# A change to a kernel

A Trainium2 kernel in raw Bass. Each change is traced through the code before it is run; then its result is given, and at the end why.

## The inputs

From the reference program:

~~~python
D_MODEL = 1024
BATCH = 1
SEQ = 256
DEPTH = 1
N_HEADS = 8
QK_NOPE_DIM = 64
QK_ROPE_DIM = 32
V_HEAD_DIM = 64
Q_LORA_RANK = 384
KV_LORA_RANK = 256
ROPE_BASE = 10000.0
Q_BLOCK = 128
QK_DIM = QK_NOPE_DIM + QK_ROPE_DIM
ATTN_WIDTH = N_HEADS * V_HEAD_DIM
CONV_CHANNELS = 512
CONV_KERNEL = 31
N_GROUPS = 4
EXPERTS_PER_GROUP = 8
TOP_K_IN_GROUP = 2
D_EXPERT = 128
EPS = 1e-6
SPLIT_POINTS = tuple(int(v) for v in np.cumsum([Q_LORA_RANK, KV_LORA_RANK, QK_ROPE_DIM, 2 * CONV_CHANNELS]))
IN_COLS = Q_LORA_RANK + KV_LORA_RANK + QK_ROPE_DIM + 2 * CONV_CHANNELS + 2 * D_MODEL
DEPTH_2 = 2
CHUNK = 64
N_MIXERS = 2
GDN_QK_HEADS = 8
GDN_V_HEADS = 16
GDN_HEAD_DIM = 128
GDN_QK_WIDTH = GDN_QK_HEADS * GDN_HEAD_DIM
GDN_V_WIDTH = GDN_V_HEADS * GDN_HEAD_DIM
GDN_CONV_CH = 2 * GDN_QK_WIDTH + GDN_V_WIDTH
GDN_IN_WIDTH = GDN_CONV_CH + GDN_V_WIDTH + 2 * GDN_V_HEADS
CONV_WIDTH = 4
FOX_HEADS = 16
FOX_HEAD_DIM = 64
FOX_WIDTH = FOX_HEADS * FOX_HEAD_DIM
def setup_inputs(seed=0):
    out = dict(first_inputs(seed))
    for name, value in second_inputs(seed + 1).items():
        if name != "x":
            out[name + "_2"] = value
    return out
def setup_inputs(seed=0):
    import zlib
    import numpy as np
    out = dict(_drawn_inputs(seed))
    spreads = {}
    factors = {'ada_b': 3.096,
     'norm1_g': 8.0,
     'norm2_g': 5.966,
     'q_norm_g': 8.0,
     'kv_norm_g': 8.0,
     'conv_b': 8.0,
     'conv_ln_g': 8.0,
     'conv_ln_b': 8.0,
     'router_group_b': 8.0,
     'router_expert_b': 8.0,
     'final_norm_g': 2.706,
     'ada_b_2': 3.192,
     'a_norm_w_2': 3.118,
     'b_qn_w_2': 8.0,
     'b_kn_w_2': 8.0,
     'b_f_bias_2': 27.64}
    for name, (base, spread) in spreads.items():
        noise = np.random.default_rng([zlib.crc32(name.encode()), seed]).standard_normal(out[name].shape)
        drawn = base * np.exp(spread * noise) if base else spread * noise
        out[name] = __import__('jax').numpy.asarray(drawn.astype(out[name].dtype))
    for name, factor in factors.items():
        out[name] = (out[name] * factor).astype(out[name].dtype)
    return out
~~~

## The kernel

This version passes the check below. Parts that the changes do not touch are left out, as marked.

~~~python
from contextlib import ExitStack
import numpy as np
import concourse.bass as bass
from concourse import mybir
F32 = mybir.dt.float32
F32R = mybir.dt.float32r
I32 = mybir.dt.int32
ALU = mybir.AluOpType
ACT = mybir.ActivationFunctionType
AXX = mybir.AxisListType.X
T = 256
D = 1024
EPS = 1e-6
RING = 20480
LATE = 8192
NLOAD = 8
BIG = 1.0e30
NEG = -3.0e38
CONSTS = ("ident", "ones", "blkU", "blk1", "triU", "sel0", "sel1", "big", "m0", "m1", "m2", "m3", "m4", "m5",
          "m0T", "fox", "perm")
CIDX = {n: i * 128 for i, n in enumerate(CONSTS)}
NCONST = 128 * len(CONSTS) + 1
VECS = [("c", 8), ("c_2", 8), ("ada_b", 48), ("ada_b_2", 48), ("norm1_g", 8), ("norm2_g", 8), ("q_norm_g", 3),
        ("kv_norm_g", 2), ("conv_w", 124), ("conv_b", 4), ("conv_ln_g", 4), ("conv_ln_b", 4), ("final_norm_g", 8),
        ("norm_w_2", 16), ("a_conv_w_2", 128), ("a_norm_w_2", 1), ("b_qn_w_2", 1), ("b_kn_w_2", 1),
        ("final_norm_w_2", 8), ("freq", 1)]
VIDX = {}
_n = 0
for _name, _k in VECS:
    VIDX[_name] = _n
    _n += _k
NVEC = _n
ROWS = [("router_group_b", 4), ("router_expert_b", 32), ("a_A_log_2", 16), ("a_dt_bias_2", 16), ("b_f_bias_2", 16)]
RIDX = {}
_n = 0
for _name, _k in ROWS:
    RIDX[_name] = _n
    _n += _k
NROW = _n
def chunks():
    out = []
    def add(name, src, rows, *cols):
        out.append((name, src, rows, cols))
    def ada(a, b):
        for j in range(a, b):
            add(f"ada{j}", "ada_w", (0, D), (512 * j, 512 * j + 512))
    def ada2(layer, a, b):
        for j in range(a, b):
            add(f"ada2_{layer}_{j}", f"ada_w_2.{layer}", (0, D), (512 * j, 512 * j + 512))
    ada(0, 4)
    add("cv0", "w_in", (0, D), (672, 928), (1184, 1440))
    add("cv1", "w_in", (0, D), (928, 1184), (1440, 1696))
    add("in0", "w_in", (0, D), (0, 512))
    add("in1", "w_in", (0, D), (512, 672))
    add("gt0", "w_in", (0, D), (1696, 2208))
    add("uq", "w_uq", (0, 384), (0, 768))
    add("ukv", "w_ukv", (0, 256), (0, 1024))
    for j in range(6):
        ada(4 + j, 5 + j)
        if j % 2 and j < 6:
            add(f"gt{j // 2 + 1}", "w_in", (0, D), (1696 + 512 * (j // 2 + 1), 2208 + 512 * (j // 2 + 1)))
    add("wo", "w_o_attn", (0, 512), (0, 1024))
    add("wco", "w_conv_out", (0, 512), (0, 1024))
    add("wout0", "w_out", (0, D), (0, 512))
    add("wout1", "w_out", (0, D), (512, 1024))
    rest = [(0, j) for j in range(10, 12)] + [(1, j) for j in range(12)]
    for e in range(32):
        add(f"ex{e}", f"expert.{e}", None, (0, 3072))
        if e == 0:
            add("rt", "router", (0, D), (0, 36))
        if e % 2 == 1 and rest:
            layer, j = rest.pop(0)
            if layer == 0:
                ada(j, j + 1)
            else:
                ada2(j // 6, j % 6, j % 6 + 1)
    def halves(name, src, c0, c1):
        for x, c in (("a", c0), ("b", c1)):
            add(name + x, src, (0, D), (c, c + 256))
    for g in range(4):
        halves(f"gqk{g}", "a_w_in_2", 256 * g, 1024 + 256 * g)
        if g == 0:
            add("ba", "a_w_in_2", (0, D), (6144, 6176))
        halves(f"gv{g}", "a_w_in_2", 2048 + 512 * g, 2304 + 512 * g)
        halves(f"gz{g}", "a_w_in_2", 4096 + 512 * g, 4352 + 512 * g)
    for i in range(8):
        add(f"ao{i}", "a_w_out_2", (256 * i, 256 * i + 256), (0, 1024))
    for g in range(4):
        halves(f"fqk{g}", "b_w_in_2", 256 * g, 1024 + 256 * g)
        if g == 0:
            add("ff", "b_w_in_2", (0, D), (4096, 4112))
        halves(f"fvz{g}", "b_w_in_2", 2048 + 256 * g, 3072 + 256 * g)
    for i in range(4):
        add(f"bo{i}", "b_w_out_2", (256 * i, 256 * i + 256), (0, 1024))
    return out
def sizes():
    at, out = 0, {}
    for name, _, rows, cols in chunks():
        n = sum(b - a for a, b in cols) * ((rows[1] - rows[0]) // 128 if rows else 1)
        out[name] = (at, n)
        at += 128 * n
    return out, at
class Work:
    def __init__(self, nc, ctx):
        self.nc, self.ctx = nc, ctx
        self.q = {e: [] for e in ("pe", "act", "dve", "pool", "sp")}
        self.sem = {}
        self.count = {}
        self.seen = {e: {} for e in self.q}
    def counter(self, key):
        if key not in self.sem:
            self.sem[key] = self.ctx.enter_context(self.nc.semaphore(f"s_{key}"))
            self.count[key] = 0
        return self.sem[key]
    def put(self, eng, waits, fn, key=None, by=1):
        key = key or eng
        sem = self.counter(key)
        need = {}
        stack = [waits]
        while stack:
            w = stack.pop()
            if w is None:
                continue
            if isinstance(w, list):
                stack.extend(w)
            else:
                need[w[0]] = max(need.get(w[0], 0), w[1])
        ws = []
        for k, v in need.items():
            if k == "pe" and eng == "pe":
                continue
            if self.seen[eng].get(k, 0) < v:
                self.seen[eng][k] = v
                ws.append((self.sem[k], v))
        self.count[key] += by
        self.q[eng].append((ws, fn, sem, by))
        return (key, self.count[key])
    def now(self, *engs):
        return [(e, self.count[e]) for e in engs if self.count.get(e)]
    def run(self, eng, e):
        for ws, fn, sem, by in self.q[eng]:
            for s, v in ws:
                e.wait_ge(s, v)
            fn(e).then_inc(sem, by)
def build_program(nc, ins, out):
    ctx = ExitStack()
    with ctx:
        W = Work(nc, ctx)
        for k in ("pe", "act", "dve", "pool"):
            W.counter(k)
        def sb(name, shape, dt=F32):
            return ctx.enter_context(nc.sbuf_tensor(name, shape, dt))
        cst = sb("cst", [128, NCONST])
        vec = sb("vec", [128, NVEC])
        row = sb("row", [128, NROW])
        xT = sb("xT", [128, 8, T])
        hT = sb("hT", [128, 8, T])
        adaT = sb("adaT", [128, 48])
        ada2T = sb("ada2T", [128, 48])
        cact = sb("cact", [128, 16])
        modA = sb("modA", [128, 8])
        rstd = sb("rstd", [128, 2, T])
        small = sb("small", [128, 1024])
        tmpb = sb("tmpb", [128, 512])
        tmpc = sb("tmpc", [128, 512])
        sqn = sb("sqn", [128, 512])
        with ExitStack() as part:
            ring = part.enter_context(nc.sbuf_tensor("ring", [128, RING], F32))
        sb("ring_start", [128, LATE])
        xH2 = sb("xH2", [128, 8, T], F32R)
        xL2 = sb("xL2", [128, 8, T], F32R)
        wH2 = sb("wH2", [128, 2, 2048], F32R)
        wL2 = sb("wL2", [128, 2, 2048], F32R)
        with ExitStack() as part:
            def sb1(name, shape, dt=F32):
                return part.enter_context(nc.sbuf_tensor(name, shape, dt))
            arena = sb1("arena", [128, 17408])
            St = sb1("St", [128, 4, 4, 128])
            vnw = sb1("vnw", [128, 2, 4, 128])
            Ein = sb1("Ein", [128, 4, 2, 128])
            sz = sb1("sz", [128, 4, 256])
        with ExitStack() as part:
            sb1("below", [128, 3072])
            hidH = sb1("hidH", [128, 2, T], F32R)
            xH = sb1("xH", [128, 8, T], F32R)
            upH = sb1("upH", [128, 2, 2048], F32R)
            upL = sb1("upL", [128, 2, 2048], F32R)
            dnH = sb1("dnH", [128, 2, 1024], F32R)
            dnL = sb1("dnL", [128, 2, 1024], F32R)
            xL = sb1("xL", [128, 8, T], F32R)
            hidL = sb1("hidL", [128, 2, T], F32R)
            cTH = sb1("cTH", [32, T], F32R)
            cTL = sb1("cTL", [32, T], F32R)
            eyeR = sb1("eyeR", [32, 32], F32R)
        accs = [sz[:, 2 * i:2 * i + 2, :].rearrange("p i n -> p (i n)") for i in range(2)]
        banks = [ctx.enter_context(nc.psum_tensor(f"bank{i}", [128, 512], F32)) for i in range(8)]
        def C(name, p=128, n=128):
            return cst[0:p, CIDX[name]:CIDX[name] + n]
        def vcol(name, j=0, n=1):
            return vec[:, VIDX[name] + j:VIDX[name] + j + n]
        def tt(eng, o, a, b, op, w):
            return W.put(eng, w, lambda e: e.tensor_tensor(o, a, b, op))
        def stt(o, a, s, b, op0, op1, w):
            return W.put("dve", w, lambda e: e.scalar_tensor_tensor(o, a, s, b, op0, op1))
        def ts(eng, o, a, s1, s2, op0, op1, w):
            if op1 is None:
                return W.put(eng, w, lambda e: e.tensor_scalar(o, a, s1, None, op0))
            return W.put(eng, w, lambda e: e.tensor_scalar(o, a, s1, s2, op0, op1))
        def act(o, a, func, w, scale=1.0, bias=0.0, accum=None):
            if accum is not None:
                return W.put("act", w, lambda e: e.activation(o, a, func, scale=scale, bias=bias, accum_out=accum))
            return W.put("act", w, lambda e: e.activation(o, a, func, scale=scale, bias=bias))
        def cp(eng, o, a, w):
            if eng == "act":
                return W.put("act", w, lambda e: e.activation(o, a, ACT.Copy))
            return W.put(eng, w, lambda e: e.tensor_copy(o, a))
        def red(o, a, op, w):
            return W.put("dve", w, lambda e: e.tensor_reduce(o, a, AXX, op))
        def rcp(o, a, w):
            return W.put("dve", w, lambda e: e.reciprocal(o, a))
        def mms(lst, w):
            def fn(e):
                last = None
                for o, l, r, s, p in lst:
                    last = e.matmul(o, l, r, start=s, stop=p, skip_group_check=True)
                return last
            return W.put("pe", w, fn)
        def trs(lst, w):
            def fn(e):
                last = None
                for o, a in lst:
                    n = a.shape[0]
                    last = e.transpose(o, a, cst[0:n, CIDX["ident"]:CIDX["ident"] + n])
                return last
            return W.put("pe", w, fn)
        free = [(i, []) for i in range(8)]
        def take():
            i, w = free.pop(0)
            return i, w
        def give(i, *toks):
            free.append((i, list(toks)))
        place, total = sizes()
        order = [c[0] for c in chunks()]
        loaded = {}
        released = {}
        state = {"n": 0}
        spot, at = {}, 0
        for name in order:
            k = place[name][1]
            if at + k > (LATE if order.index(name) >= order.index("gqk0a") else RING):
                at = 0
            spot[name] = (at, at + k)
            at += k
        def before(n):
            lo, hi = spot[order[n]]
            out_ = [order[n - NLOAD]] if n >= NLOAD else []
            for m in range(n - 1, max(-1, n - 40), -1):
                a0, a1 = spot[order[m]]
                if a0 < hi and lo < a1:
                    out_.append(order[m])
                    if a0 <= lo:
                        break
            return out_
        def issue():
            n = state["n"]
            name = order[n]
            off, k = place[name]
            dst = ring[:, spot[name][0]:spot[name][1]]
            src = ins["wts"][off:off + 128 * k].rearrange("(p n) -> p n", n=k)
            loaded[name] = W.put("sp", [released[m] for m in before(n)], lambda e: e.dma_start(dst, src),
                                 key=f"ld{n % NLOAD}", by=16)
            state["n"] = n + 1
        def fill(upto=10 ** 6):
            while state["n"] < min(len(order), upto) and all(m in released for m in before(state["n"])):
                issue()
        def chunk(name, kt):
            fill()
            assert name in loaded, name
            ap = ring[:, spot[name][0]:spot[name][1]].rearrange("p (k n) -> p k n", k=kt)
            return ap, loaded[name]
        def done(name, tok):
            released[name] = tok
            fill()
        t_vec = W.put("sp", [], lambda e: e.dma_start(vec[:, :], ins["vec"]), key="lvec", by=16)
        posb = small[:, 0:256].bitcast(I32)
        posc = small[:, 256:258].bitcast(I32)
        t_pos = W.put("act", [], lambda e: e.dma_start(posb, ins["pos"].broadcast_to([128, T])), key="lpos", by=16)
        t_posc = W.put("act", [], lambda e: e.dma_start(posc, ins["posc"]), key="lposc", by=16)
        fill(2)
        t_cst = W.put("sp", [], lambda e: e.dma_start(cst[:, :], ins["cst"]), key="lcst", by=16)
        t_x = W.put("sp", [], lambda e: e.dma_start(xT[:, :, :], ins["xT"]), key="lx", by=16)
        t_row = W.put("act", [], lambda e: e.dma_start(row[:, :], ins["row"].broadcast_to([128, NROW])), key="lrow", by=16)
        fill()
        def silu_c():
            a = act(cact[:, 0:8], vcol("c", 0, 8), ACT.Silu, [t_vec])
            return act(cact[:, 8:16], vcol("c_2", 0, 8), ACT.Silu, [t_vec, a])
        t_c = silu_c()
        acc_free = [None, None]
        closes = [[], []]
        def close_ada(stage=None):
            for i in ((0, 1) if stage is None else (stage,)):
                while closes[i]:
                    closes[i].pop(0)()
        acc_n = [0]
        def ada_gen(name, dst, bias, c0, out):
            ap, tl = chunk(name, 8)
            s = acc_n[0] % 2
            acc_n[0] += 1
            acc = accs[s]
            for k in range(8):
                if k == 2:
                    close_ada(0)
                if k == 6:
                    close_ada(1)
                w_ = [tl, t_c, acc_free[s]]
                if k == 0:
                    t = ts("dve", acc, ap[:, 0, :], cact[:, c0:c0 + 1], None, ALU.mult, None, w_)
                else:
                    t = stt(acc, ap[:, k, :], cact[:, c0 + k:c0 + k + 1], acc, ALU.mult, ALU.add, [t])
                if k % 2 and k < 7:
                    yield
            done(name, t)
            def columns():
                b, wb = take()
                t2 = mms([(banks[b][:, n:n + 1], acc[:, 128 * n:128 * n + 128], C("ones", 128, 1), True, True)
                          for n in range(4)], [t, wb, t_cst])
                acc_free[s] = t2
                def close():
                    t3 = tt("dve", dst, banks[b][:, 0:4], bias, ALU.add, [t2, t_vec])
                    give(b, t3)
                    out.append(t3)
                closes[1].append(close)
            closes[0].append(columns)
            yield
        def ada1(j, out):
            return ada_gen(f"ada{j}", adaT[:, 4 * j:4 * j + 4], vcol("ada_b", 4 * j, 4), 0, out)
        def ada2(i, out):
            return ada_gen(f"ada2_{i // 6}_{i % 6}", ada2T[:, 4 * i:4 * i + 4], vcol("ada_b_2", 4 * i, 4), 8, out)
        def stat(sq, n, width, w, lhs=None):
            b, wb = take()
            l = C("ones") if lhs is None else lhs
            t = mms([(banks[b][:, 0:width], l, sq(i), i == 0, i == n - 1) for i in range(n)], [wb, t_cst] + w)
            return b, t
        def root(o, p, scale, w):
            t = act(o, p, ACT.Ln, w, scale=scale, bias=epsc)
            return t, act(o, o, ACT.Exp, [t], scale=-0.5)
        epsc = cst[:, NCONST - 1:NCONST]
        class Stats:
            def __init__(self, gcol=None, at=0, w=None):
                self.g, self.w = gcol, w
                self.sq = arena[:, at:at + 2048].rearrange("p (k t) -> p k t", k=8)
                self.b, self.wb = take()
                self.pend, self.n, self.last = [], 0, None
                self.free = {}
            def square(self, k, w):
                t = [act(self.sq[:, k % 4, :], xT[:, k, :], ACT.Square, [w, self.free.get(k % 4), t_sq[0], self.w])]
                if self.g is not None:
                    t.append(act(self.sq[:, 4 + k % 4, :], xT[:, k, :], ACT.Square, [w], scale=self.g(k)))
                self.pend.append((k, t))
            def mm(self):
                k, t = self.pend.pop(0)
                p = banks[self.b]
                n = self.n
                lst = [(p[:, 0:256], C("ones"), self.sq[:, k % 4, :], n == 0, n == 7)]
                if self.g is not None:
                    lst.append((p[:, 256:512], C("ones"), self.sq[:, 4 + k % 4, :], False, n == 7))
                self.last = mms(lst, [t, self.wb, t_cst])
                self.free[k % 4] = self.last
                self.n += 1
            def run(self, gen, lag=2):
                for _ in gen:
                    while len(self.pend) > lag:
                        self.mm()
                while self.pend:
                    self.mm()
                assert self.n == 8
        t_sq = [None]
        def modulate(r, A, B, w, wfree, o, wx):
            out_t = []
            for k in range(8):
                t3 = stt(o[:, k, :], xT[:, k, :], A(k), r, ALU.mult, ALU.mult, [w, wfree, wx[k]])
                if B is not None:
                    t3 = act(o[:, k, :], o[:, k, :], ACT.Identity, [t3], bias=B(k))
                out_t.append(t3)
            return out_t
        def modulate2(r, A, B, w, wfree, wx, oh, ol, wo):
            out_h, out_x = [], []
            for k in range(8):
                y = stt(hT[:, k, :], xT[:, k, :], A(k), r, ALU.mult, ALU.mult, [w, wfree, wx[k]])
                a = act(oh[:, k, :], hT[:, k, :], ACT.Identity, [y, wo], bias=B(k))
                l = stt(ol[:, k, :], hT[:, k, :], B(k), oh[:, k, :].bitcast(F32), ALU.add, ALU.subtract, [a, wo])
                out_x.append(l)
                out_h.append(ts("pool", hT[:, k, :], hT[:, k, :], B(k), None, ALU.add, None, [l]))
            return out_h, out_x
        def norm_mod2(S_, A, B, wx, wA, wfree, oh, ol, wo):
            t1, t2 = root(rstd[:, 0, :], banks[S_.b][:, 0:T], 1.0 / D, [S_.last, wfree])
            give(S_.b, t1)
            t_sq[0] = S_.last
            return modulate2(rstd[:, 0, :], A, B, [t2, wA], wfree, wx, oh, ol, wo)
        def norm_mod(S_, A, B, wx, wA, wfree, o=None):
            o = hT if o is None else o
            t1, t2 = root(rstd[:, 0, :], banks[S_.b][:, 0:T], 1.0 / D, [S_.last, wfree])
            give(S_.b, t1)
            t_sq[0] = S_.last
            return modulate(rstd[:, 0, :], A, B, [t2, wA], wfree, o, wx)
        def tile_mm(p, lhs, rhs, kt, w, each_k=None):
            if each_k is None:
                return mms([(p, lhs(k), rhs(k), k == 0, k == kt - 1) for k in range(kt)], w)
            for k in range(kt):
                t = mms([(p, lhs(k), rhs(k), k == 0, k == kt - 1)], [w, each_k[k]])
            return t
        def linear(name, kt, rhs, wr, tiles, sink, rows=128, each_k=None):
            ap, tl = chunk(name, kt)
            n = 0
            while n < len(tiles):
                b, wb = take()
                toks = []
                for s in range(min(2, len(tiles) - n)):
                    c0 = tiles[n + s]
                    p = banks[b][0:rows, 256 * s:256 * s + 256]
                    t = tile_mm(p, lambda k: ap[:, k, c0:c0 + rows], rhs, kt, [tl, wb] + wr, each_k)
                    each_k = None
                    if n + s == len(tiles) - 1:
                        done(name, t)
                    toks.append((n + s, p, t))
                    yield
                done_t = [toks[-1][2]]
                for j, p, _ in toks:
                    done_t = [sink(j, p, done_t), toks[-1][2]]
                give(b, *done_t)
                n += len(toks)
        def each(gen):
            for _ in gen:
                pass
        def weave(main, *others):
            acc = [0.0] * len(others)
            for n_ in main:
                for i, (g, r) in enumerate(others):
                    acc[i] += r * (1 if n_ is None else n_)
                    while acc[i] >= 1:
                        acc[i] -= 1
                        next(g, None)
        H = lambda k: hT[:, k, :]
        def high(o, x, w):
            return act(o, x, ACT.Copy, w)
        def low(eng, o, x, h, w):
            return tt(eng, o, x, h.bitcast(F32), ALU.subtract, w)
        def three(p, wh_, wl_, xh, xl, start, stop):
            return [(p, wh_, xh, start, False), (p, wl_, xh, False, False), (p, wh_, xl, False, stop)]
        late = [n for n in order[order.index("gqk0a"):] if n not in ("ba", "ff")]
        split, used = {}, {}
        late_w = []
        def splitter():
            for i, name in enumerate(late):
                ap, tl_ = chunk(name, 1)
                split[name] = []
                w = [used[late[i - 2]]] if i >= 2 else late_w
                for q in range(4):
                    c = slice(512 * q, 512 * q + 512)
                    if name[0] in "fab" and q == 0:
                        a = cp("dve", wH2[:, i % 2, c], ap[:, 0, c], [tl_, w])
                    else:
                        a = high(wH2[:, i % 2, c], ap[:, 0, c], [tl_, w])
                    eng = "dve" if (q == 3 and name[0] == "f") or (q % 2 and name[0] in "ab") or (q == 3 and i < 2) else "pool"
                    split[name].append(low(eng, wL2[:, i % 2, c], ap[:, 0, c], wH2[:, i % 2, c], [a]))
                    if q == 3:
                        done(name, list(split[name]))
                    yield
        spg = splitter()
        def ahead(name, n):
            i = late.index(name) + 1
            for _ in range(n):
                if i < len(late) and len(split.get(late[i], ())) < 4:
                    next(spg)
        def parts(name, kt):
            while len(split.get(name, ())) < 4:
                next(spg)
            s_ = late.index(name) % 2
            v = lambda x: x[:, s_, :].rearrange("p (k n) -> p k n", k=kt)
            return v(wH2), v(wL2), split[name]
        def split_x(src, w, engs=("dve", "pool"), at=0):
            out_ = []
            for k in range(src.shape[1]):
                wk = [w[k] if isinstance(w, list) and len(w) == src.shape[1] else w, x_free]
                a = high(xH2[:, at + k, :], src[:, k, :], wk)
                out_.append(low(engs[k % 2], xL2[:, at + k, :], src[:, k, :], xH2[:, at + k, :], [a]))
            return out_
# ... lines 488 to 557 left out
        def chain(*gens):
            for g_ in gens:
                yield from g_
        def partial(name, kts, src, w, yb, first, last, sink=None):
            ap, tl = chunk(name, len(kts))
            for n in range(8):
                p = banks[yb[n // 2][0]][:, 256 * (n % 2):256 * (n % 2) + 256]
                t = mms([(p, ap[:, i, 128 * n:128 * n + 128], src(k), first and i == 0 and n % 2 == 0,
                          last and i == len(kts) - 1) for i, k in enumerate(kts)], [tl, w, yb[n // 2][1]])
                if n == 7:
                    done(name, t)
                if last and n % 2:
                    a = sink(n - 1, banks[yb[n // 2][0]][:, 0:256], t)
                    give(yb[n // 2][0], sink(n, p, [t, a]))
                yield
        A = arena
# ... lines 574 to 597 left out
        MAGIC = 12582912.0
        C1, C2, C3 = 6.28125, 0.0019350051879882812, 3.01991604e-07
        ang2 = hT[64:96, 1, :]
        def reduced(shift, o, w):
            r = hT[64:96, 2, :]
            t = ts("dve", kk_, ang, 1.0 / (2 * np.pi), shift / (2 * np.pi), ALU.mult, ALU.add, w)
            t = ts("dve", kk_, kk_, MAGIC, None, ALU.add, None, [t])
            t = ts("dve", kk_, kk_, -MAGIC, None, ALU.add, None, [t])
            t = stt(r, kk_, -C1, ang, ALU.mult, ALU.add, [t])
            t = stt(r, kk_, -C2, r, ALU.mult, ALU.add, [t])
            t = stt(r, kk_, -C3, r, ALU.mult, ALU.add, [t])
            t = ts("dve", r, r, float(shift), 3.1415925, ALU.add, ALU.min, [t])
            t = ts("dve", r, r, -3.1415925, None, ALU.max, None, [t])
            return act(o, r, ACT.Sin, [t])
# ... lines 612 to 629 left out
        tmk = [cp("pool", m1k[:, q, :], gat[:, q, :], [tmk, W.now("pe")]) for q in range(2)]
        tz = W.put("pool", [], lambda e: e.memset(ub[:, :, 0:30], 0.0))
        tu = {}
        def conv_in(half):
# ... lines 634 to 664 left out
        def conv():
            for k in range(31):
                for n in range(4):
                    wcol = vcol("conv_w", 31 * n + k)
                    src = ub[:, n, k:k + 256]
                    if k == 0:
                        tconv[n] = ts("dve", cacc[:, n, :], src, wcol, vcol("conv_b", n), ALU.mult, ALU.add, [tu[n], tz])
                    else:
                        tconv[n] = stt(cacc[:, n, :], src, wcol, cacc[:, n, :], ALU.mult, ALU.add, [tconv[n]])
                yield
# ... lines 675 to 678 left out
        def taps(n):
            for _ in range(n):
                next(gc_, None)
        tl = {}
        def sink_in0(j, p, t):
            dst = qlat[:, j, :] if j < 3 else kvl[:, 0, :]
            tl[j] = cp("act" if j % 2 else "dve", dst, p, [t])
            return tl[j]
        for _ in linear("in0", 8, H, [th], [0, 128, 256, 384], sink_in0):
            taps(2)
        def sink_in1(j, p, t):
            if j == 0:
                tl[4] = cp("dve", kvl[:, 1, :], p, [t])
                return tl[4]
            tl[5] = cp("act", krp[0:96, :], p[0:96, :], [t])
            return tl[5]
# ... lines 695 to 704 left out
        def gates():
            for j in range(4):
                def sink(i, p, t, j=j):
                    tg[4 * j + i] = cp("dve" if i % 2 else "act", gat[:, 4 * j + i, :], p, [t, t_lat[0]])
                    return tg[4 * j + i]
                yield from linear(f"gt{j}", 8, H, [th], [0, 128, 256, 384], sink)
# ... lines 711 to 772 left out
        t3 = tt("dve", krp[64:96, :], krp[64:96, :], sc3[64:96, 0, :], ALU.add, [t1, t2])
        tkr = W.put("pool", [t3], lambda e: e.tensor_copy(
            kT[64:96, :, :], krp[64:96, :].rearrange("p (o t) -> p o t", o=1).broadcast_to([32, 8, 256])))
        prev = [t3]
# ... lines 777 to 794 left out
        def attention1(h):
# ... lines 796 to 804 left out
            for q in range(2):
                o, i0, i1, ac = s_[:, q, :], banks[b][:, 256 * q:256 * q + 256], m1k[:, q, :], st[:, q:q + 1]
                m.append(W.put("dve", [t, old("e"), tmk, W1], lambda e, o=o, i0=i0, i1=i1, ac=ac: e.tensor_tensor_reduce(
                    o, i0, i1, SC1, NEG, ALU.add, ALU.max, ac)))
            give(b, *m)
# ... lines 810 to 859 left out
        def sink_wo(j, p, t):
            y1[j] = tt("dve", gat[:, j, :], p, gat[:, j, :], ALU.mult, [t, tgs])
            return y1[j]
        each(linear("wo", 4, lambda k: oT1[:, k, :], [[to1[h] for h in range(8)]], [128 * i for i in range(8)], sink_wo))
        y2 = {}
        def sink_wco(j, p, t):
            a = tt("dve", gat[:, 8 + j, :], p, gat[:, 8 + j, :], ALU.mult, [t, tgs])
            y2[j] = tt("pool", yc[:, j, :], gat[:, j, :], gat[:, 8 + j, :], ALU.add, [a, y1[j], wy])
            return a
# ... lines 869 to 872 left out
        def add_x(col, tg_):
            def sink_at(base):
                def sink(j, p, t):
                    n = base + j
                    tx[n] = stt(xT[:, n, :], p, col(n), xT[:, n, :], ALU.mult, ALU.add, [t, tg_, tx.get(n)])
                    if stats:
                        stats[0].square(n, tx[n])
                    return tx[n]
                return sink
            return sink_at
# ... lines 883 to 885 left out
        def split_up(e):
            ap, tl_ = chunk(f"ex{e}", 1)
            a = high(upH[:, e % 2, :], ap[:, 0, 0:2048], [tl_, t_up.get(e - 2), w_w])
            tsu[e] = [low("pool", upL[:, e % 2, 1024 * i:1024 * i + 1024], ap[:, 0, 1024 * i:1024 * i + 1024],
                          upH[:, e % 2, 1024 * i:1024 * i + 1024], [a]) for i in range(2)]
        def split_down(e):
            ap, tl_ = chunk(f"ex{e}", 1)
            a = high(dnH[:, e % 2, :], ap[:, 0, 2048:3072], [tl_, t_dn.get(e - 2), w_w])
            tsd[e] = low("dve", dnL[:, e % 2, :], ap[:, 0, 2048:3072], dnH[:, e % 2, :], [a])
            done(f"ex{e}", [tsu[e], tsd[e]])
# ... lines 896 to 910 left out
        def up_mm(e, each_k=None):
            gl_ = upL[:, e % 2, :].rearrange("p (w k n) -> p w k n", w=2, k=8)
            gh_ = upH[:, e % 2, :].rearrange("p (w k n) -> p w k n", w=2, k=8)
            b, wb = take()
            for w_ in range(2):
                p = banks[b][:, 256 * w_:256 * w_ + 256]
                for k in range(8):
                    t = mms(three(p, gh_[:, w_, k, :], gl_[:, w_, k, :], xH[:, k, :], xL[:, k, :], k == 0, k == 7),
                            [tsu[e][w_], wb, txs[k]])
            t_up[e] = t
            return b, t
# ... lines 922 to 936 left out
        def down(e):
            lst = []
            for n in range(8):
                lst += three(banks[yb[n // 2][0]][:, 256 * (n % 2):256 * (n % 2) + 256], dnH[:, e % 2, 128 * n:128 * n + 128],
                             dnL[:, e % 2, 128 * n:128 * n + 128], hidH[:, e % 2, :], hidL[:, e % 2, :],
                             e == 0 and n % 2 == 0, e == 31)
            t = mms(lst, [thid[e], tsd[e], [w for _, w in yb] if e == 0 else None])
            hidr[e % 2] = t_dn[e] = t
            return t
# ... lines 946 to 948 left out
                for w_ in range(2):
                    sl = slice(1024 * w_ + 128 * k, 1024 * w_ + 128 * k + 128)
                    t = mms(three(banks[bs[e][0]][:, 256 * w_:256 * w_ + 256], upH[:, e, sl], upL[:, e, sl], xH[:, k, :],
                                  xL[:, k, :], k == 0 and w_ == 0, k == 7), [tsu[e], bs[e][1], txs[k]])
                t_up[e] = t
        pend = {e: (bs[e][0], t) for e in range(2)}
        split_down(0)
        ap, tlr = chunk("rt", 8)
        b, wb = take()
        lst = [(banks[b][:, 36 * q:36 * q + 36], hT[:, k, 128 * q:128 * q + 128], ap[:, k, :], k == 0, k == 7)
               for q in range(2) for k in range(8)]
        t = mms(lst, [tlr, wb, th])
        done("rt", t)
        split_up(2)
        split_down(1)
        pend[2] = up_mm(2)
        R = small
        wR = W.now("act", "pool")
        lg = R[:, 0:72].rearrange("p (q n) -> p q n", q=2)
        tb = tt("dve", lg, banks[b][:, 0:72].rearrange("p (q n) -> p q n", q=2),
                row[:, 0:36].rearrange("p (o n) -> p o n", o=1).broadcast_to([128, 2, 36]), ALU.add, [t, t_row, wR])
        give(b, tb)
        def bc(ap_, n):
            return ap_.rearrange("p (q o) -> p q o", o=1).broadcast_to([128, 2, n])
        rp = {"at": 72}
        def rt(n):
            a = R[:, rp["at"]:rp["at"] + 2 * n]
            rp["at"] += 2 * n
            return a if n == 1 else a.rearrange("p (q n) -> p q n", q=2)
        gl = lg[:, :, 0:4]
        g_mx, g_d, g_e, g_s, g_v, g_oh, g_ix, g_mi = rt(1), rt(4), rt(4), rt(1), rt(1), rt(4), rt(4), rt(1)
        iota = cst[:, CIDX["perm"] + 100:CIDX["perm"] + 108].rearrange("p (o n) -> p o n", o=1)
        def first_max(x, n, m, oh, ix, mi, w):
            t = tt("dve", oh, x, bc(m, n), ALU.is_equal, w)
            t = stt(ix, oh, -16.0, iota[:, :, 0:n].broadcast_to([128, 2, n]), ALU.mult, ALU.add, [t])
            t = red(mi, ix, ALU.min, [t])
            return tt("dve", oh, ix, bc(mi, n), ALU.is_equal, [t])
        t = red(g_mx, gl, ALU.max, [tb])
        t1 = tt("dve", g_d, gl, bc(g_mx, 4), ALU.subtract, [t])
        t1 = act(g_e, g_d, ACT.Exp, [t1])
        t1 = red(g_s, g_e, ALU.add, [t1])
        t1 = rcp(g_v, g_s, [t1])
        t2 = first_max(gl, 4, g_mx, g_oh, g_ix, g_mi, [t])
        pr_ = rt(32)
        es, e_mx, e_d, e_e, e_s, e_r = rt(8), rt(1), rt(8), rt(8), rt(1), rt(1)
        pp, v1, o1, ix, mi, pm, v2, o2, vs, vr, wg, fac, cmb = (rt(8), rt(1), rt(8), rt(8), rt(1), rt(8), rt(1), rt(8), rt(1),
                                                               rt(1), rt(8), rt(1), rt(32))
        for q in range(2):
            t3 = tt("dve", pr_[:, q, :].rearrange("p (g e) -> p g e", g=4), lg[:, q, 4:36].rearrange("p (g e) -> p g e", g=4),
                    g_oh[:, q, :].rearrange("p (g o) -> p g o", o=1).broadcast_to([128, 4, 8]), ALU.mult, [t2, tb])
            t2 = t3
            t4 = red(es[:, q, :].rearrange("p (e o) -> p e o", o=1), pr_[:, q, :].rearrange("p (g e) -> p e g", g=4), ALU.add, [t3])
        t = red(e_mx, es, ALU.max, [t4])
        t = tt("dve", e_d, es, bc(e_mx, 8), ALU.subtract, [t])
        t = act(e_e, e_d, ACT.Exp, [t])
        t = red(e_s, e_e, ALU.add, [t])
        t = rcp(e_r, e_s, [t])
        t = tt("dve", pp, e_e, bc(e_r, 8), ALU.mult, [t])
        t = red(v1, pp, ALU.max, [t])
        t = first_max(pp, 8, v1, o1, ix, mi, [t])
        t = stt(pm, o1, -4.0, pp, ALU.mult, ALU.add, [t])
        t = red(v2, pm, ALU.max, [t])
        t = first_max(pm, 8, v2, o2, ix, mi, [t])
        t = tt("dve", o1, o1, o2, ALU.add, [t])
        t = tt("dve", vs, v1, v2, ALU.add, [t])
        t = rcp(vr, vs, [t])
        t = tt("dve", fac, vr, g_v, ALU.mult, [t, t1])
        t = tt("dve", wg, pp, o1, ALU.mult, [t])
        t = tt("dve", wg, wg, bc(fac, 8), ALU.mult, [t])
        for q in range(2):
            t = tt("dve", cmb[:, q, :].rearrange("p (g e) -> p g e", g=4),
                   g_oh[:, q, :].rearrange("p (g o) -> p g o", o=1).broadcast_to([128, 4, 8]),
                   wg[:, q, :].rearrange("p (o e) -> p o e", o=1).broadcast_to([128, 4, 8]), ALU.mult, [t])
        b, wb = take()
        t = trs([(banks[b][0:32, 128 * q:128 * q + 128], cmb[:, q, :]) for q in range(2)], [wb, t])
        tcT = cp("dve", cT, banks[b][0:32, 0:256], [t])
        give(b, tcT)
        a = high(cTH[:, :], cT, [tcT, te])
        tcTs.append(low("dve", cTL[:, :], cT, cTH[:, :], [a]))
        thid.clear()
        for e in range(2):
            up_post(e, pend.pop(e))
        yb = [take() for _ in range(4)]
        ta2, tag = [], []
        gad = chain(*[ada1(j, tag) for j in range(10, 12)], *[ada2(i, ta2) for i in range(12)])
        for _ in range(2):
            next(gad, None)
        down(0)
        up_post(2, pend.pop(2))
        split_up(3)
        split_down(2)
        down(1)
        for e in range(3, 32):
            for _ in range(2):
                next(gad, None)
            if e < 31:
                split_up(e + 1)
            up_post(e, up_mm(e))
            down(e - 1)
            split_down(e)
        each(gad)
        close_ada()
        late_w += [released[m] for m in order[order.index("gqk0a") - 12:order.index("gqk0a")]]
        for _ in range(8):
            next(spg)
        t = down(31)
        F1 = Stats(lambda k: vcol("final_norm_g", k))
        for n in range(8):
            tx[n] = stt(xT[:, n, :], banks[yb[n // 2][0]][:, 256 * (n % 2):256 * (n % 2) + 256], adaT[:, 40 + n:41 + n],
                        xT[:, n, :], ALU.mult, ALU.add, [t, tag, tx[n]])
            if n % 2:
                give(yb[n // 2][0], tx[n])
            F1.square(n, tx[n])
            if n:
                F1.mm()
        F1.mm()
        t = ts("dve", modA[:, :], ada2T[:, 8:16], 1.0, None, ALU.add, None, [ta2, W.now("dve")])
        t = tt("dve", modA[:, :], modA[:, :], vcol("norm_w_2", 0, 8), ALU.mult, [t])
        tA = tt("dve", modA[:, :], modA[:, :], vcol("final_norm_g", 0, 8), ALU.mult, [t])
        wn = W.now("pe", "dve", "act")
        r1_, r2_ = rstd[:, 0, :], rstd[:, 1, :]
        t1, t2 = root(r1_, banks[F1.b][:, 0:T], 1.0 / D, [F1.last, wn])
        t3 = tt("dve", r2_, r1_, r1_, ALU.mult, [t2, wn])
        t3 = tt("dve", r2_, r2_, banks[F1.b][:, 256:512], ALU.mult, [t3])
        give(F1.b, t1, t3)
        t_sq[0] = F1.last
        t4, t5 = root(r2_, r2_, 1.0 / D, [t3])
        t6 = tt("dve", r2_, r2_, r1_, ALU.mult, [t5])
        th, txs = modulate2(r2_, lambda k: modA[:, k:k + 1], lambda k: ada2T[:, k:k + 1], [t6, tA, ta2], wn,
                            [tx[k] for k in range(8)], xH2, xL2, late_w)
        tx = dict(enumerate(modulate(r1_, lambda k: vcol("final_norm_g", k), None, [t2], th, xT, [tx[k] for k in range(8)])))
        S = small
        wS = W.now("pe", "act", "pool", "dve")
        def s2(i):
            return S[:, 32 * i:32 * i + 32]
        def s3_(i):
            return s2(i).rearrange("p (q h) -> p q h", q=2)
        beta, gx, gm, gcs, gcol, egl, beg, bhf = s3_(0), s3_(1), s3_(2), s3_(3), s3_(4), s3_(5), s3_(6), s3_(7)
        glx = S[:, 256:320]
        gcT = S[0:16, 320:576]
        def decays():
            ap, tlb = chunk("ba", 8)
            b, wb = take()
            t = mms([(banks[b][:, 32 * q:32 * q + 32], hT[:, k, 128 * q:128 * q + 128], ap[:, k, :], k == 0, k == 7)
                     for q in range(2) for k in range(8)], [tlb, wb, th])
            done("ba", t)
            yield
            ps = banks[b][:, 0:64].rearrange("p (q n) -> p q n", q=2)
            t1 = act(beta, ps[:, :, 0:16], ACT.Exp, [t, wS], scale=-1.0)
            t2 = tt("dve", gx, ps[:, :, 16:32], row[:, RIDX["a_dt_bias_2"]:RIDX["a_dt_bias_2"] + 16]
                    .rearrange("p (o n) -> p o n", o=1).broadcast_to([128, 2, 16]), ALU.add, [t, t1, wS])
            give(b, t2)
            t1 = ts("dve", beta, beta, 1.0, None, ALU.add, None, [t1])
            t_beta = rcp(beta, beta, [t1])
            t3 = stt(gm, gx, -1.0, gx, ALU.mult, ALU.min, [t2])
            t3 = act(gm, gm, ACT.Exp, [t3])
            t3 = act(gm, gm, ACT.Ln, [t3], bias=1.0)
            t3 = stt(gx, gx, 0.0, gm, ALU.max, ALU.add, [t3])
            eA = S[:, 576:592]
            t4 = act(eA, row[:, RIDX["a_A_log_2"]:RIDX["a_A_log_2"] + 16], ACT.Exp, [t_row, wS])
            t3 = stt(gx, gx, -1.0, eA.rearrange("p (o n) -> p o n", o=1).broadcast_to([128, 2, 16]), ALU.mult, ALU.mult, [t3, t4])
            yield
            b, wb = take()
            lst = []
            for i, n in enumerate(("blkU", "blk1", "sel0", "sel1")):
                lst.append((banks[b][:, 32 * i:32 * i + 32], C(n), s2(1), True, True))
            t = mms(lst, [wb, t3])
            t5 = cp("dve", gcs, banks[b][:, 0:32].rearrange("p (q h) -> p q h", q=2), [t, wS])
            t6 = tt("dve", egl, banks[b][:, 32:64].rearrange("p (q h) -> p q h", q=2), gcs, ALU.subtract, [t5])
            t7 = act(glx, banks[b][:, 64:128], ACT.Exp, [t6, wS])
            give(b, t6, t7)
            t_glx = t7
            t_egl = act(egl, egl, ACT.Exp, [t6])
            t8 = act(gcol, gcs, ACT.Exp, [t5])
            t_beg = tt("dve", beg, gcol, beta, ALU.mult, [t8, t_beta])
            t_bhf = ts("dve", bhf, beta, 0.5, None, ALU.mult, None, [t_beta])
            yield
            b, wb = take()
            t = trs([(banks[b][0:16, 128 * q:128 * q + 128], gcs[:, q, :]) for q in range(2)], [wb, t5])
            t_gcT = cp("dve", gcT, banks[b][0:16, 0:256], [t])
            give(b, t_gcT)
            t_gc = t5
            dec.update(beta=t_beta, glx=t_glx, egl=t_egl, beg=t_beg, bhf=t_bhf, gcT=t_gcT, gc=t_gc)
            yield
        dec = {}
        og = A[:, 0:4096].rearrange("p (k t) -> p k t", k=16)
        qks = [A[:, o:o + 1024].rearrange("p (k t) -> p k t", k=4) for o in (4096, 7168)]
        vz = A[:, 5120:7168].rearrange("p (k t) -> p k t", k=8)
        vbt = A[:, 8192:9216].rearrange("p (i q n) -> p i q n", i=4, q=2)
        kbg = A[:, 9216:10240].rearrange("p (i q n) -> p i q n", i=4, q=2)
        kdc = A[:, 10240:11264].rearrange("p (i q n) -> p i q n", i=4, q=2)
        qdc = A[:, 11264:12288].rearrange("p (i t) -> p i t", i=4)
        Lh = A[:, 12288:13312].rearrange("p (i q n) -> p i q n", i=4, q=2)
        Lt = A[:, 13312:14336].rearrange("p (i q n) -> p i q n", i=4, q=2)
        At = A[:, 14336:15360].rearrange("p (i q n) -> p i q n", i=4, q=2)
        Bt = A[:, 15360:16384].rearrange("p (i q n) -> p i q n", i=4, q=2)
        aT = A[:, 16384:17408].rearrange("p (i q n) -> p i q n", i=4, q=2)
        raw = {}
        w_g0 = W.now("pe", "dve", "act", "pool")
        last_use = {("qk", -2): w_g0, ("qk", -1): w_g0, "vz": w_g0}
        sqn_free = [None]
        def conv4(dst, p, tile, t, wfree):
            wc = lambda k: vcol("a_conv_w_2", 4 * tile + k)
            a = act(dst, p, ACT.Copy, [t, wfree], scale=wc(3))
            for k in (2, 1, 0):
                s = 3 - k
                a = stt(dst[:, s:256], p[:, 0:256 - s], wc(k), dst[:, s:256], ALU.mult, ALU.add, [a])
            return a
        def sigmoid(o, x, w):
            t = act(o, x, ACT.Exp, w, scale=-1.0)
            t = act(o, o, ACT.Ln, [t], bias=1.0)
            return act(o, o, ACT.Exp, [t], scale=-1.0)
        def project(g):
            tok = {}
            qk = qks[g % 2]
            def fin(dst, a, key):
                i = tok.setdefault("count", 0)
                tok["count"] += 1
                tb_ = tmpc[:, 256 * (i % 2):256 * (i % 2) + 256]
                th_ = sigmoid(tb_, dst, [a, tok.get(("f", i - 2)), tok0.get(i % 2)])
                r = stt(dst, tb_, 2.0, dst, ALU.mult, ALU.mult, [th_])
                tok[("f", i)] = r
                tok0[i % 2] = r
                tok[key] = r
                return r
            def sink_qk(j, p, t):
                tile = (2 * g + j) if j < 2 else (8 + 2 * g + j - 2)
                a = conv4(qk[:, j, :], p, tile, t, last_use[("qk", g - 2)])
                fin(qk[:, j, :], a, ("qk", j))
                return a
            def sink_v(j, p, t):
                a = conv4(vz[:, j, :], p, 16 + 4 * g + j, t, last_use["vz"])
                fin(vz[:, j, :], a, ("v", j))
                return a
            def sink_z(j, p, t):
                a = cp("act", vz[:, 4 + j, :], p, [t, last_use["vz"]])
                fin(vz[:, 4 + j, :], a, ("z", j))
                return a
            yield from linear3(f"gqk{g}", txs, sink_qk, first=g == 0)
            gv = linear3(f"gv{g}", txs, sink_v)
            next(gv)
# ... lines 1190 to 1426 left out
        def out_proj(name, src, groups, toks, y_, first, last, sink=None):
            for n_, g in enumerate(groups):
                at_ = 4 * (g % 2)
                if g - 2 in xread:
                    x_free[:] = [xread[g - 2]]
                tt_ = split_x(src[:, 4 * g:4 * g + 4, :], toks(g), at=at_)
                for i in range(2):
                    yield from partial3(f"{name}{2 * g + i}", [at_ + 2 * i, at_ + 2 * i + 1], tt_, y_,
                                        first and n_ == 0 and i == 0, last and g == groups[-1] and i == 1, sink)
                xread[g] = W.now("pe")
# ... lines 1437 to 1499 left out
        def fproj(g):
            X = fsets[g % 2]
            wf = ftok.get(("end", g - 2), w_f0)
            tk = {}
            def sink(j, p, t):
                tk[j] = cp("act" if j % 2 else "dve", X["qk"][:, j, :], p, [t, wf])
                return tk[j]
# ... lines 1507 to 1566 left out
        def fhead(h):
            g, i = h // 4, h % 4
            X, tk = fsets[g % 2], ftok[g]
            if True:
# ... lines 1571 to 1587 left out
                for q, (a0, a1) in enumerate(((0, 128), (128, 384))):
                    o_, i0, i1, ac = Sb[n][:, a0:a1], banks[b][:, a0:a1], Cb[n][:, a0:a1], st[:, q:q + 1]
                    m.append(W.put("dve", [t, c1, c2, c3, hist("e"), w_f0], lambda e, o_=o_, i0=i0, i1=i1, ac=ac:
                                   e.tensor_tensor_reduce(o_, i0, i1, 1.0, NEG, ALU.add, ALU.max, ac)))
                ftok[("s", h)] = m
# ... lines 1593 to 1638 left out
        tf = norm_mod(stats.pop(), lambda k: vcol("final_norm_w_2", k), None, [tx[k] for k in range(8)], [t_vec],
                      W.now("pe", "pool", "dve", "act"), o=hT)
        to = W.put("sp", [tf], lambda e: e.dma_start(out, hT[:, :, :]), key="out", by=16)
        block = ctx.enter_context(nc.Block())
        @block.sync
        def _(e):
            W.run("sp", e)
            e.wait_ge(W.sem["out"], 16)
        @block.tensor
        def _(e):
            W.run("pe", e)
        @block.scalar
        def _(e):
            W.run("act", e)
        @block.vector
        def _(e):
            W.run("dve", e)
        @block.gpsimd
        def _(e):
            W.run("pool", e)
# ... lines 1659 to 1689 left out
    def cols(x):
        return x.reshape(-1, 128).T
# ... lines 1692 to 1708 left out
    def tiled(w):
        return w.reshape(-1, 128, w.shape[1]).transpose(1, 0, 2)
# ... lines 1711 to 1730 left out
def kernel(**inputs):
    import concourse.bacc as _bacc
    from concourse.bass_utils import run_bass_kernel_spmd as _run
    nc = _bacc.Bacc("TRN2", target_bir_lowering=False, num_devices=1)
    arrays = layout(inputs)
    ins = {n: nc.dram_tensor(f"in_{n}", x.shape, mybir.dt.from_np(x.dtype), kind="ExternalInput").ap()
           for n, x in arrays.items()}
    out = nc.dram_tensor("out_0", (128, 8, T), F32, kind="ExternalOutput").ap()
    build_program(nc, ins, out)
    r = _run(nc, [{f"in_{n}": x for n, x in arrays.items()}], core_ids=[0])
    y = r.results[0]["out_0"]
    return np.ascontiguousarray(y.transpose(1, 0, 2).reshape(D, T).T)[None]
~~~

## The check

Each version is built for the chip and then run in the instruction-level simulator with its race detector on. The run must end, and the outputs must be finite and agree with the reference within bounds. A version can fail by a data race, a semaphore race, a deadlock, NaN or inf, wrong values, a read of memory that it has not written, or a refusal by the build. The simulator fills memory that was never written with NaN and refuses most reads of bytes that still belong to an earlier tile.

## Change 1, to the kernel above

~~~diff
--- before.py
+++ after.py
@@ -141,7 +141,9 @@
         for ws, fn, sem, by in self.q[eng]:
             for s, v in ws:
                 e.wait_ge(s, v)
-            fn(e).then_inc(sem, by)
+            i = fn(e)
+            if sem is not None:
+                i.then_inc(sem, by)
 def build_program(nc, ins, out):
     ctx = ExitStack()
     with ctx:
@@ -344,6 +346,8 @@
         def root(o, p, scale, w):
             t = act(o, p, ACT.Ln, w, scale=scale, bias=epsc)
             return t, act(o, o, ACT.Exp, [t], scale=-0.5)
+        def exp_ln():
+            W.q["act"].append(([], lambda e: e.preload_act_table_set("natural_log_exp_and_others"), None, 0))
         epsc = cst[:, NCONST - 1:NCONST]
         class Stats:
             def __init__(self, gcol=None, at=0, w=None):
@@ -1066,6 +1070,7 @@
         t = tt("dve", modA[:, :], modA[:, :], vcol("norm_w_2", 0, 8), ALU.mult, [t])
         tA = tt("dve", modA[:, :], modA[:, :], vcol("final_norm_g", 0, 8), ALU.mult, [t])
         wn = W.now("pe", "dve", "act")
+        exp_ln()
         r1_, r2_ = rstd[:, 0, :], rstd[:, 1, :]
         t1, t2 = root(r1_, banks[F1.b][:, 0:T], 1.0 / D, [F1.last, wn])
         t3 = tt("dve", r2_, r1_, r1_, ALU.mult, [t2, wn])
~~~

### Trace

1. Hunks in diff order.
   - `Work.run`: `fn(e).then_inc(sem, by)` becomes `i = fn(e)`, then `if sem is not None: i.then_inc(sem, by)`. It touches the emission of every queue entry on all five engines.
   - `exp_ln()`: a new helper that appends `([], lambda e: e.preload_act_table_set("natural_log_exp_and_others"), None, 0)` straight to `W.q["act"]`. No buffer, bank or semaphore is named.
   - The call `exp_ln()` sits after `wn = W.now("pe", "dve", "act")` and before the `root(r1_, ...)` of the second layer's entry.

2. The `run` hunk. Entries made by `put` are `(ws, fn, sem, by)` with `sem = self.counter(key)`, a semaphore object and never None. For them `i = fn(e)` followed by `i.then_inc(sem, by)` is the old expression in two lines. The loop variables are `ws, fn, sem, by`, and the inner loop uses `s, v`; `i` is a fresh local, so nothing is shadowed. The entry lambdas of `fn` do not read `i` from `run`. This closes by the equality of the two forms.

3. The new entry in `run`. Its tuple has four members, matching the unpacking. `ws` is `[]`, so no wait is emitted. `fn(e)` calls the builder on the scalar engine, because `@block.scalar` runs `W.run("act", e)`. With `sem` None, `then_inc` is skipped, so a builder method that returns None does no harm.

4. Do the semaphore counts shift? `put` raises `self.count[key] += by` and returns the new count; `exp_ln` bypasses `put`, so `W.count["act"]` is unchanged. Suppose the count is N at the call. The next act entry, the Ln of `root`, returns ("act", N+1). At run time the preload adds nothing, and the Ln increments to N+1. Every later wait value agrees with the increments. `seen` is also untouched, and with no waits in the entry it needs no record.

5. Does the missing wait leave an access unordered? The load's operand is a table select; it reads no SBUF tile and no PSUM bank of the kernel. It changes the active activation tables. The Trainium skill's ScalarE page calls `ACT_TABLE_LOAD` a real instruction on that engine, and the PSUM page says the ScalarE queue is strict FIFO. The neighbours before it are the squares of `F1.square(n, tx[n])` (n = 0..7, two each); the one after is Ln into `rstd[:, 0, :]`. Could the load swap tables under a Square still in the pipe? The ScalarE page prices each set switch as load plus DRAIN, and compiler-placed loads stand between ACTIVATEs in just this position, so an extra load is of the same kind. No semaphore-tracked memory is involved.

6. Are the tables right for the functions that follow? The next functions are Ln, then Exp in `root`, then Ln and Exp again for `r2_`, then `ACT.Identity` in `modulate2`. The ScalarE page says `natural_log_exp_and_others` has both exp and ln, and that cheap functions such as copy and identity appear in every set as filler. Later `ACT.Exp` and `ACT.Ln` in `decays` and `sigmoid` fit too. If some later left-out line uses another function, is it evaluated with the wrong table? The same page says a pass puts a load before every activation that needs one, so a preload does not pin the set for good.

7. Is the builder call accepted? The name `preload_act_table_set` is not defined in the kernel; it belongs to the engine object. The set name matches the skill's spelling exactly, and the kernel is built on `_bacc.Bacc`, a layer that handles the instruction stream. The Trainium skill does not say how that method takes its argument or whether the scalar engine carries it. The runtime rejects the older string-named opcode, yet set names are resolved to ids at compile time, so a string argument here need not reach the runtime. This remains the one open point, a possible refusal or attribute error.

8. Definition order. `exp_ln` is defined inside `build_program` beside `root`, and it closes over `W`, defined at the top. Its call comes much later in the same function. `wn` was taken before the call, and the count does not change, so its placement has no effect on `wn`.

9. Could numerics move? Ln and Exp may be evaluated from another set's tables than those chosen before. Both sets approximate within the ULP budgets of the page (exp 400), far below any plausible output bound, and a simulator result would stay finite.

10. Weighing. No memory access, count or wait changes. The riskiest new item is the unsynchronised table load, closed by the `None` semaphore guard, the unchanged `W.count["act"]` and the in-order ScalarE queue. The residue is acceptance of the method by the build. The forecast is that the version meets the check, with a smaller chance of a build refusal.

Verdict before the run: it passes the check (chance of passing: 88 in 100).

### Result

The version passed the check.

## Why change 1 passed

A near version failed with a semaphore race:

~~~text
SemaphoreRace: Activation (I-8125) increments semaphore 101:s_act from 273 to 274 and is not ordered after PE (I-3588)'s wait for it >= 267, which can be met by Activation (I-8111) (incremented it to 266), Activation (I-8112) (incremented it to 267) and also by Activation (I-8111) (incremented it to 266) and this update: on hardware the wait may pass after either.
~~~

From that version to this one:

~~~diff
--- before.py
+++ after.py
@@ -142,5 +142,7 @@
             for s, v in ws:
                 e.wait_ge(s, v)
-            fn(e).then_inc(sem, by)
+            i = fn(e)
+            if sem is not None:
+                i.then_inc(sem, by)
 def build_program(nc, ins, out):
     ctx = ExitStack()
@@ -346,5 +348,5 @@
             return t, act(o, o, ACT.Exp, [t], scale=-0.5)
         def exp_ln():
-            W.put("act", [], lambda e: e.preload_act_table_set("natural_log_exp_and_others"))
+            W.q["act"].append(([], lambda e: e.preload_act_table_set("natural_log_exp_and_others"), None, 0))
         epsc = cst[:, NCONST - 1:NCONST]
         class Stats:
~~~

The riskiest point is the preload's completion. `exp_ln()` comes right after the sixteen F1 squares, with no waits. In the near version `W.put("act", [], ...)` made it increment `s_act`.

The message has I-8125 take `s_act` from 273 to 274; it is likely the preload. Counting back sixteen squares puts them at 258 to 273, so 266 and 267 are the pair for k = 4, and PE I-3588's wait for 267 is likely that pair's `F1.mm()`. The message says 266 plus this update could also reach 267, so PE might pass before I-8112.

Waits up to 265 were covered: squares 4 to 7 wait, through `self.free.get(k % 4)`, on the matmuls of k = 0 to 3. No printed Activation entry before the preload waits on the k = 4 matmul.

The rule behind the message: an increment that a wait did not count, but could help meet, must be ordered after that wait or after the increments that the wait counted. The squares of k = 5 to 7 also increment `s_act` without waiting on the k = 4 matmul, and the passing version keeps them, so the detector evidently counts the preload, but not a later square, as able to finish before I-8112; nothing printed says why. The tuple ending `None, 0`, with `if sem is not None`, removes the increment. The next one is `root`'s Ln, which waits on `F1.last`.

The trace in hindsight. The forecast was right. Steps 3 and 4 decided it: the entry adds no increment, and `W.count["act"]` does not move. The trace never asked what an increment on this wait-free entry would have done, so it saw a bookkeeping match rather than the race avoided; step 5's FIFO argument would not have closed that. The pass settles step 7's doubt that the build might refuse `preload_act_table_set`, and step 9's doubt about values, within the check. Steps 6 and 7 rested partly on unprinted builder behaviour, and step 6 also on left-out lines. Step 5's table swap under a running Square is settled for the simulator only; on a chip it is not run.

To carry over. When an instruction without waits is added to a queue whose semaphore counts completions, check whether its increment could stand in for an earlier one still pending that another engine waits for. An entry other than a DMA that nobody waits on can leave the count alone.
